# A change to a kernel

A Trainium2 kernel in raw Bass. Each change is traced through the code before it is run; then its result is given, and at the end why.

## The inputs

From the reference program:

~~~python
D_MODEL = 1024
BATCH = 1
SEQ = 512
DEPTH = 1
MIX_WIDTH = D_MODEL
ATTN_WIDTH = MIX_WIDTH // 2
SSM_WIDTH = MIX_WIDTH - ATTN_WIDTH
HEAD_DIM = 64
N_HEADS = ATTN_WIDTH // HEAD_DIM
DILATED_BRANCHES = ((128, 1), (512, 4), (2048, 16))
BLOCK = 128
SSM_GROUP = 16
N_SSM_GROUPS = SSM_WIDTH // SSM_GROUP
STATE_DIM = 64
D_FF = 2816
IN_WIDTH = 3 * ATTN_WIDTH + SSM_WIDTH
NORM_EPS = 1e-6
DT_MIN = 1e-3
DT_MAX = 1e-1
DEPTH_2 = 2
D_MIX = D_MODEL
D_POOL = D_MIX // 2
D_HGRN = D_MIX - D_POOL
POOL_WINDOWS = (2, 4, 8, 16)
N_POOL_GROUPS = len(POOL_WINDOWS)
POOL_GROUP_DIM = D_POOL // N_POOL_GROUPS
HGRN_HEADS = 4
HGRN_HEAD_DIM = D_HGRN // HGRN_HEADS
CHUNK = 64
D_IN = D_POOL + 4 * D_HGRN
D_FF_2 = ((8 * D_MODEL // 3 + 127) // 128) * 128
ALPHA = (2.0 * DEPTH_2) ** 0.25
BETA = (8.0 * DEPTH_2) ** -0.25
LN_EPS = 1e-5
RMS_EPS = 1e-6
_drawn_inputs = setup_inputs
def setup_inputs(seed=0):
    out = dict(first_inputs(seed))
    for name, value in second_inputs(seed + 1).items():
        if name != "x":
            out[name + "_2"] = value
    return out
def setup_inputs(seed=0):
    import zlib
    import numpy as np
    out = dict(_drawn_inputs(seed))
    spreads = {}
    factors = {'a_re': 64.0,
     'b_glu': 8.0,
     'ffn2_post_g': 3.235,
     'pool_scale_2': 8.0,
     'hgrn_norm_g_2': 24.543,
     'b_re': 2.845,
     'b_im': 2.882,
     'c_re': 2.846,
     'c_im': 2.725}
    for name, (base, spread) in spreads.items():
        noise = np.random.default_rng([zlib.crc32(name.encode()), seed]).standard_normal(out[name].shape)
        drawn = base * np.exp(spread * noise) if base else spread * noise
        out[name] = __import__('jax').numpy.asarray(drawn.astype(out[name].dtype))
    for name, factor in factors.items():
        out[name] = (out[name] * factor).astype(out[name].dtype)
    return out
~~~

## The kernel

This version passes the check below. Parts that the changes do not touch are left out, as marked.

~~~python
import math
import concourse.bass as bass
from concourse import mybir
P = 128
T = 512
D = 1024
KD = D // P
NF = 2816 // P
F32 = mybir.dt.float32
F32R = mybir.dt.float32r
U8 = mybir.dt.uint8
ALU = mybir.AluOpType
ACT = mybir.ActivationFunctionType
AX_X = mybir.AxisListType.X
MUL, ADD, SUB = ALU.mult, ALU.add, ALU.subtract
ALPHA = 4.0 ** 0.25
NR = 3
NH = 3
# ... lines 19 to 30 left out
def stream_plan():
# ... lines 32 to 37 left out
    def ffn_in(gate, up, base):
        for j in range(0, NF, 2):
            groups((gate, gate, up, up), (j, j + 1, base + j, base + j + 1))
# ... lines 41 to 58 left out
class Queue:
    def __init__(self, sem):
        self.sem = sem
        self.ops = []
        self.n = 0
    def __call__(self, fn, *waits, sig=True):
        self.ops.append((waits, fn, sig))
# ... lines 66 to 68 left out
        return (self.sem, self.n)
def flat(waits):
    for w in waits:
        if w is None:
            continue
        if isinstance(w, list):
            yield from flat(w)
        else:
            yield w
def run_queue(eng, queue):
    seen = {}
    for waits, fn, sig in queue.ops:
        need = {}
        for sem, value in flat(waits):
            if value > max(seen.get(id(sem), 0), need.get(id(sem), (None, 0))[1]):
                need[id(sem)] = (sem, value)
        for key, (sem, value) in need.items():
            eng.wait_ge(sem, value)
            seen[key] = value
        ins = fn(eng)
        if sig is True:
# ... lines 90 to 96 stand in the diff
    ds = [nc.alloc_semaphore(f"ds{i}") for i in range(NR)]
    dx = [nc.alloc_semaphore(f"dx{i}") for i in range(4)]
    pe, act, dve, pool = (Queue(sem[n]) for n in ("pe", "act", "dve", "pool"))
    sp = Queue(None)
    top = [1152]
    def at(name, shape, dt, offset=None):
        size = math.prod(shape[1:]) * (1 if dt == U8 else 4)
        if offset is None:
# ... lines 105 to 107 left out
    X = at("X", [P, KD, T], F32)
    Hh = at("Hh", [P, KD, T], F32R)
    Hl = at("Hl", [P, KD, T], F32R)
# ... lines 111 to 114 left out
    msk = at("msk", [P, 8, P], U8)
    ones = at("ones", [P, P], F32)
    epsc = at("epsc", [P, 4], F32)
    gh = at("gh", [P, 16], F32)
    rcol = at("rcol", [P, 48], F32)
    hcol = at("hcol", [P, 32], F32)
    small = at("small", [P, 64], F32)
    acc = at("acc", [P, T], F32)
    zsum = at("zsum", [P, T], F32)
    Rb = at("Rb", [P, T], F32)
    MUb = at("MUb", [P, T], F32)
    tmp = [at(f"tmp{i}", [P, T], F32) for i in range(5)]
    dgt = at("dgt", [P, 4, P], F32)
    sq = at("sq", [P, T], F32)
# ... lines 129 to 133 left out
    arena = top[0]
# ... lines 135 to 142 left out
    Ah, _ = ar("Ah", [P, NF, T], F32R)
    Al, _ = ar("Al", [P, NF, T], F32R)
    Y, _ = ar("Y", [P, KD, T], F32)
    cur[0] = arena
    Qf, _ = ar("Qf", [P, 4, T], F32)
    Kf, _ = ar("Kf", [P, 4, T], F32)
    Vt, _ = ar("Vt", [P, 4, T], F32)
# ... lines 150 to 154 left out
    Gre, _ = ar("Gre", [P, 16, 9, 16], F32)
    Gim, _ = ar("Gim", [P, 16, 9, 16], F32)
    Wri, o_wr = ar("Wri", [P, 2, 16, 8, 16], F32)
    W3, _ = ar("W3", [P, 32, P], F32, o_u2)
    yh, _ = ar("yh", [P, 4, T], F32R, o_u2)
    yl, _ = ar("yl", [P, 4, T], F32R, o_u2 + 8192)
    yg, _ = ar("yg", [P, 4, T], F32, o_up)
    Kr, _ = ar("Kr", [P, 32, P], F32, o_w1)
    Y2, _ = ar("Y2", [P, 8, T], F32, o_w1)
    FS, _ = ar("FS", [P, 64, 2, 16], F32, o_wr)
    XS, _ = ar("XS", [P, 64, 2, 16], F32, o_wr + 8192)
    Wt, _ = ar("Wt", [P, 16, 8, 16], F32, o_pt)
    Gt, _ = ar("Gt", [P, 16, 9, 16], F32, o_wr)
    cur[0] = arena
    QP, _ = ar("QP", [P, 4, T], F32)
    KS, _ = ar("KS", [P, 4, T], F32)
    FT, _ = ar("FT", [P, 4, T], F32)
    TT, _ = ar("TT", [P, 4 * T], F32)
    V2, _ = ar("V2", [P, 4, T], F32)
    Sc, _ = ar("Sc", [P, 4, 4, T], F32)
    Sg, _ = ar("Sg", [P, 4, T], F32)
    Oh, _ = ar("Oh", [P, 4, T], F32)
    U3, _ = ar("U3", [P, 4, 16 + T], F32)
    PA, _ = ar("PA", [P, 2, 16 + T], F32)
    Dp, Cn = zsum, MUb
    bank_t = [nc.alloc_psum_tensor(f"bank{i}", [P, T], F32) for i in range(8)]
    bfree = [[] for _ in range(8)]
    bnext = [0]
    def bank():
        while bfree[bnext[0] % 8] is None:
            bnext[0] += 1
        i = bnext[0] % 8
        bnext[0] += 1
        w = bfree[i]
        bfree[i] = None
        return i, bank_t[i], w
    def c(name, i=None, n=1):
        a, b = COLS[name]
        return cst[:, a:b] if i is None else cst[:, a + i:a + i + n]
    ident = c("ident")
    def mm(out, lhsT, rhs, start, stop, *waits, sig=False, skip=False):
        return pe(lambda e: e.matmul(out, lhsT, rhs, start=start, stop=stop, skip_group_check=skip),
                  *waits, sig=sig)
    def tr(out, in_, idn, *waits, sig=False):
        return pe(lambda e: e.transpose(out, in_, idn), *waits, sig=sig)
    def A(out, in_, func, *waits, **kw):
        return act(lambda e: e.activation(out, in_, func, **kw), *waits)
    def tt(q, out, a, b, op, *waits):
        return q(lambda e: e.tensor_tensor(out, a, b, op), *waits)
    def ts(q, out, a, s1, s2, op0, op1, *waits):
        if op1 is None:
            return q(lambda e: e.tensor_scalar(out, a, s1, None, op0), *waits)
        return q(lambda e: e.tensor_scalar(out, a, s1, s2, op0, op1), *waits)
    def stt(out, a, s, b, op0, op1, *waits, **kw):
        return dve(lambda e: e.scalar_tensor_tensor(out, a, s, b, op0, op1, **kw), *waits)
    def f32(ap):
        return ap.bitcast(F32)
# ... lines 212 to 217 left out
    def prep(u):
        if u >= n_units:
            return
        r, h = u % NR, u % NH
        hi = A(whi[:, h, :], wraw[:, r, :], ACT.Copy, (ds[r], 16 * (u // NR + 1)), unit_used.get(u - NH))
        lo_done[u] = tt(dve, wlo[:, h, :], wraw[:, r, :], f32(whi[:, h, :]), SUB, hi)
        load(u + NR)
# ... lines 225 to 232 left out
    def mm3(out, sh, sl, mh, ml, start, stop, waits, unit, sig=False):
        mm(out, sh, mh, start, False, *waits)
# ... lines 235 to 239 left out
    def gemm_group(mh, ml, hw):
        banks = [bank() for _ in range(4)]
        for k in range(KD):
            for i in range(4):
                hi, lo, w, unit = wtile()
# ... lines 245 to 248 left out
    def gemm_tokens(toks, hw):
        banks = [bank() for _ in range(4)]
        for k in range(KD):
            hi, lo, w, unit = wtile(4)
            for m in range(4):
                out = banks[m][1][:, :]
                ww = [w, hw[k], banks[m][2] if k == 0 else None]
                mm(out, toks(Hh, k, m), hi, k == 0, False, *ww)
                mm(out, toks(Hl, k, m), hi, False, False)
                last = k == KD - 1
                t = mm(out, toks(Hh, k, m), lo, False, last, sig=m == 3 and (last or unit is not None))
            if unit is not None:
                unit_used[unit] = t
        return [b[0] for b in banks], t
    def gemm_row(nk, mh, ml, mw, mid=None):
        i, b, w0 = bank()
        for k in range(nk):
            hi, lo, w, unit = wtile()
            t = mm3(b[:, :], hi, lo, mh[:, k, :], ml[:, k, :], k == 0, k == nk - 1,
                    [w, mw[k], w0 if k == 0 else None], unit, sig=k == nk - 1)
            if mid is not None:
                mid(k)
        return i, t
    for k in range(0, KD, 2):
        sp(lambda e, k=k: e.dma_start(X[:, k:k + 2, :], x_d[:, k:k + 2, :]), sig=dx[k // 2])
        if k == 0:
            sp(lambda e: e.dma_start(cst[:, :], cst_d), sig=sem["s_cst"])
    for u in range(NR):
        load(u)
    sp(lambda e: e.dma_start(tmp[4][:, :], s5_d[:, 0, :]), sig=sem["s_s5"])
    sp(lambda e: e.dma_start(MUb[:, :], s5_d[:, 1, :]), sig=sem["s_s5"])
    sp(lambda e: e.dma_start(Y[:, 0:2, :], msk_d), sig=sem["s_msk"])
    cst_in = (sem["s_cst"], 16)
    ones_in = pool(lambda e: e.memset(ones[:, :], 1.0))
# ... lines 283 to 298 stand in the diff
            lo = tt(dve, Hl[:, k, :], src, f32(Hh[:, k, :]), SUB, hi, ready, state["h_used"])
        else:
# ... lines 301 to 370 stand in the diff
        for j in range(0, NF, 2):
# ... lines 372 to 484 stand in the diff
        a_re, a_im, ldt = c("a_re"), c("a_im"), c("log_dt")
        def S(i):
            return sp5[:, i, :]
        s5_in = (sem["s_s5"], 32)
        seq = [None]
        def v(fn):
            seq[0] = dve(fn, seq[0], cst_in)
            return seq[0]
        def vtt(o, a, b, op):
            return v(lambda e: e.tensor_tensor(o, a, b, op))
        def vts(o, a, s1, s2, op0, op1=None):
            if op1 is None:
                return v(lambda e: e.tensor_scalar(o, a, s1, None, op0))
            return v(lambda e: e.tensor_scalar(o, a, s1, s2, op0, op1))
        def vstt(o, a, s, b, op0, op1):
# ... lines 500 to 511 stand in the diff
        vstt(S(5), S(4), -c1, S(2), MUL, ADD)
# ... lines 513 to 521 stand in the diff
        def PW(i, m):
            return pw[:, i, m, :]
        v(lambda e: e.memset(PW(0, 0), 1.0))
        v(lambda e: e.memset(PW(1, 0), 0.0))
        vtt(PW(0, 1), S(3), S(9), MUL)
        vtt(PW(1, 1), S(3), S(8), MUL)
        for m in range(2, 9):
            vtt(S(10), PW(0, m - 1), PW(0, 1), MUL)
            vtt(S(11), PW(1, m - 1), PW(1, 1), MUL)
            vtt(PW(0, m), S(10), S(11), SUB)
# ... lines 532 to 537 stand in the diff
            vts(PW(4, m), PW(1, 7 - m), 1.0, None, MUL)
        vts(M8[:, 0, 0:16], PW(0, 8), 1.0, None, MUL)
# ... lines 540 to 545 stand in the diff
        vtt(S(11), S(11), S(12), ADD)
        v(lambda e: e.reciprocal(S(12), S(11)))
        vtt(S(13), S(10), a_re, MUL)
        vtt(S(14), PW(1, 1), a_im, MUL)
        vtt(S(13), S(13), S(14), ADD)
        vtt(S(13), S(13), S(12), MUL)
        vtt(S(14), PW(1, 1), a_re, MUL)
# ... lines 553 to 572 stand in the diff
            return pw[:, i, 0:n, :].rearrange("p m a -> p a m").unsqueeze(3).to_broadcast([P, 16, n, 16])
        def chans(ap, n):
            return ap.unsqueeze(2).to_broadcast([P, 16, n, 16])
        seq = [af]
        def p(o, a, b, op):
            for pr in range(0, 16, 4):
                last = pool(lambda e, pr=pr: e.tensor_tensor(o[:, pr:pr + 4], a[:, pr:pr + 4], b[:, pr:pr + 4], op),
                            *seq)
            seq[0] = last
# ... lines 582 to 587 left out
        p(wre, wre, Wt[:, :, :, :], SUB)
        p(wim, rr, bi, MUL)
        p(Wt[:, :, :, :], ri, br, MUL)
        w_in = p(wim, wim, Wt[:, :, :, :], ADD)
        return w_in
    def s5_big2(w1_read):
        def powers(i, n):
            return pw[:, i, 0:n, :].rearrange("p m a -> p a m").unsqueeze(3).to_broadcast([P, 16, n, 16])
        seq = [[w1_read, state["arena"]]]
        def p(o, a, b, op):
            for pr in range(0, 16, 4):
                last = pool(lambda e, pr=pr: e.tensor_tensor(o[:, pr:pr + 4], a[:, pr:pr + 4], b[:, pr:pr + 4], op),
                            *seq)
            seq[0] = last
            return last
        cr = MUb[:, 0:256].rearrange("p (a b) -> p a b", b=16).unsqueeze(2).to_broadcast([P, 16, 9, 16])
        ci = MUb[:, 256:512].rearrange("p (a b) -> p a b", b=16).unsqueeze(2).to_broadcast([P, 16, 9, 16])
        gr, gi, gt = Gre[:, :, :, :], Gim[:, :, :, :], Gt[:, :, :, :]
        p(gr, powers(0, 9), cr, MUL)
        p(gt, powers(1, 9), ci, MUL)
        p(gr, gr, gt, SUB)
# ... lines 609 to 619 stand in the diff
            e = A(U2[:, :, m, :], b[:, :].rearrange("p (g n) -> p g n", n=16), ACT.Copy, t, rc, state["arena"],
                  scale=rcol[:, 4 + m:5 + m])
            bfree[banks[m]] = [e]
            u2.append(e)
        banks, t = gemm_group(Hh, Hl, hw)
        qk = []
        for i in range(4):
            e = stt(Qf[:, i, :], bank_t[banks[i]][:, :], 0.125, Rb[:, :], MUL, MUL, t, rb, state["arena"])
            bfree[banks[i]] = [e]
            qk.append(e)
        ups = []
        for q in range(8):
            i, b, w0 = bank()
            for s in range(4):
                t = tr(b[0:64, s * P:(s + 1) * P], U2[:, 4 * q + s, :, :], ident, u2, w0, cst_in, sig=s == 3)
            src = b[0:64, :].rearrange("p (g j s) -> p g j s", g=4, s=2)
            e1 = A(Up[0:64, 4 * q:4 * q + 4, :], src[:, :, :, 0], ACT.Copy, t, state["arena"])
            e2 = A(Up[64:128, 4 * q:4 * q + 4, :], src[:, :, :, 1], ACT.Copy, t, state["arena"])
            bfree[i] = [e2]
            ups.append(e2)
        u2_read = t
        banks, t = gemm_group(Hh, Hl, hw)
        for i in range(4):
            e = tt(dve, Kf[:, i, :], bank_t[banks[i]][:, :], Rb[:, :], MUL, t, rb, state["arena"])
            bfree[banks[i]] = [e]
            qk.append(e)
        state["Rb_used"] = e
        w1 = []
        for q in range(8):
            i, b, w0 = bank()
            for s in range(4):
                t = tr(b[:, s * P:(s + 1) * P], Wri[:, s % 2, 2 * q + s // 2, :, :], ident, w_in, w0, cst_in,
                       sig=s == 3)
            for s in range(2):
                src = b[:, s * 256:(s + 1) * 256].rearrange("p (r g q) -> p g r q", r=2, g=2)
# ... lines 655 to 663 left out
        banks, t = gemm_tokens(lambda h, k, m: h[:, k, m * P:(m + 1) * P], hw)
# ... lines 665 to 674 left out
        for q in range(4):
# ... lines 676 to 682 left out
            for g2 in range(2):
                for ri in range(2):
                    dst = FS[64 * g2:64 * g2 + 64, :, ri, 4 * q:4 * q + 4].rearrange("p j a -> p a j")
                    src = v4[64 * ri:64 * ri + 64, :, g2, :]
# ... lines 687 to 712 left out
        for m in range(8):
            sp(lambda en, m=m: en.dma_start(W3[16 * m:16 * m + 16, :, 16 * m:P], Kr[0:16, :, 0:P - 16 * m]), e, w3z,
               sig=sem["s_w3"])
        w3_in = (sem["s_w3"], 16 * 8)
        sp(lambda en: en.dma_start(Dp[:, :], att_d[:, 0, :]), state["zsum_used"], sig=sem["s_att"])
        sp(lambda en: en.dma_start(Cn[:, :], att_d[:, 1, :]), g_in, sig=sem["s_att"])
        att_in = (sem["s_att"], 32)
# ... lines 720 to 723 left out
        for j in range(63):
            xj = XS[:, j, :, :].rearrange("p a b -> p (a b)").unsqueeze(1).to_broadcast([P, 2, 32])
            a = pool(lambda e, xj=xj: e.tensor_tensor(st, xj, M, MUL), xw, fs, s5_in, sx)
            b_ = pool(lambda e, j=j: e.tensor_tensor(XS[:, j + 1, :, :], st[:, :, 0:16], FS[:, j, :, :], ADD), a)
            xw = pool(lambda e, j=j: e.tensor_tensor(XS[:, j + 1, :, :], XS[:, j + 1, :, :], st[:, :, 16:32], ADD), b_)
        state["small_used"] = xw
        def s5_out():
            y2 = []
            for q in range(8):
# ... lines 733 to 742 left out
                src = b[0:64, :].rearrange("p (s t n) -> p s t n", s=4, t=8)
# ... lines 744 to 753 left out
            for cb in range(4):
# ... lines 755 to 761 left out
                hi = A(yh[:, cb, :], yg[:, cb, :], ACT.Copy, g, mats_read)
                lo = tt(dve, yl[:, cb, :], yg[:, cb, :], f32(yh[:, cb, :]), SUB, hi, mats_read)
                yw.append([hi, lo])
            return yw
        def head(h):
# ... lines 767 to 770 left out
            for tb in range(4):
# ... lines 772 to 776 left out
                s1 = stt(s[:, 0:n], Dp[:, T - n:T], -slope, b[:, 0:n], MUL, ADD, t, att_in, state["tmp"][tb % 2])
# ... lines 778 to 795 left out
            if h % 2 == 0:
                state["ob"] = bank()
            i, b, w0 = state["ob"]
            for sb in range(4):
                t = mm(b[r, sb * P:T], Vt[:, sb, 64 * h:64 * h + 64], PT[:, sb, sb * P:T], sb == 0, sb == 3, vt, ptw, w0,
# ... lines 801 to 804 left out
            hi = A(Hh[:, hb, :], b[:, :], ACT.Copy, t, state["h_used"])
            lo = tt(dve, Hl[:, hb, :], b[:, :], f32(Hh[:, hb, :]), SUB, hi, state["h_used"])
            bfree[i] = [hi, lo]
            return [hi, lo]
        mw = []
        for h in range(HEADS):
            m = head(h)
            if m:
                mw.append(m)
            if h == 5:
                yw = s5_out()
        for nb in range(4):
            i, t = gemm_row(4, yh, yl, yw)
            s = A(tmp[nb][:, :], bank_t[i][:, :], ACT.Sigmoid, t, state["tmp"][nb], cst_in, bias=c("b_glu", nb))
            bfree[i] = [s]
            m = tt(dve, tmp[nb][:, :], tmp[nb][:, :], yg[:, nb, :], MUL, s)
            hi = A(Hh[:, 4 + nb, :], tmp[nb][:, :], ACT.Copy, m, state["h_used"])
            lo = tt(dve, Hl[:, 4 + nb, :], tmp[nb][:, :], f32(Hh[:, 4 + nb, :]), SUB, hi, state["h_used"])
            state["tmp"][nb] = lo
            mw.append([hi, lo])
        state["zsum_used"] = state["MUb_used"] = lo
        state["arena"] = [t, lo]
# ... lines 827 to 836 stand in the diff
        banks, t = gemm_group(Hh, Hl, hw)
        ft, ks = [], []
        for h in range(4):
            b = bank_t[banks[h]]
            s = A(FT[:, h, :], b[:, :], ACT.Sigmoid, t, af)
            s2 = A(KS[:, h, :], b[:, :], ACT.Sigmoid, t, af, scale=-1.0)
            bfree[banks[h]] = [s2]
            ft.append(ts(dve, FT[:, h, :], FT[:, h, :], hcol[:, 8 + 4 * l + h:9 + 4 * l + h],
                         hcol[:, 4 * l + h:4 * l + h + 1], MUL, ADD, s, lb_in))
            ks.append(ts(dve, KS[:, h, :], KS[:, h, :], hcol[:, 8 + 4 * l + h:9 + 4 * l + h], None, MUL, None, s2, lb_in))
        banks, t = gemm_group(Hh, Hl, hw)
        qp = []
        for h in range(4):
            e = A(QP[:, h, :], bank_t[banks[h]][:, :], ACT.Copy, t, af, scale=P ** -0.5)
            bfree[banks[h]] = [e]
            qp.append(e)
# ... lines 853 to 855 left out
        cur = {"q": qp, "k": ks, "t": [ft], "T": fflat, "toff": 0, "used": None, "sw": []}
        def decays(n):
            if n == 0:
                return
            if n == 1:
                cur["q"] = [tt(dve, flat4, flat4, fflat, MUL, cur["q"], ft, cur["used"])]
                return
            m = n // 2
            nb = 4 * T // n
# ... lines 865 to 875 left out
        def level(li):
            decays(LEVELS[li])
            sw = []
            for h in range(4):
# ... lines 880 to 886 left out
                src = b[:, :].rearrange("p (i t) -> p i t", i=4)
# ... lines 888 to 914 left out
        banks, t = gemm_tokens(lambda h, k, m: h[:, k, m * P:(m + 1) * P], hw)
# ... lines 916 to 922 left out
        banks, t = gemm_group(Hh, Hl, hw)
# ... lines 924 to 930 left out
        banks, t = gemm_group(Hh, Hl, hw)
        h_used = t
# ... lines 933 to 938 left out
        mw = [None] * KD
        pw_ = []
        pa = None
        for g in range(4):
            w = 2 << g
            src, sw_ = U3[:, g, :], ug[g]
            d = 1
            n = 0
            while d < w:
                dst = PA[:, n % 2, :]
                sw_ = tt(pool, dst[:, 16:16 + T], src[:, 16:16 + T], src[:, 16 - d:16 - d + T], ADD, sw_, zp, pa)
                src = dst
# ... lines 951 to 954 left out
            e1 = stt(p_[:, :], last[:, 16:16 + T], 1.0 / w, U3[:, g, 16:16 + T], MUL, SUB, sw_, state["tmp"][g])
            e2 = tt(dve, tmp[4][:, 0:16], last[:, 16:32], c("rcount", 16 * g, 16), MUL, sw_, cst_in, state["tmp"][4])
            e3 = tt(dve, p_[:, 0:16], tmp[4][:, 0:16], U3[:, g, 16:32], SUB, e2, e1)
            pa = e2
            state["tmp"][4] = e3
            hi = A(Hh[:, g, :], p_[:, :], ACT.Copy, e3, h_used)
            lo = tt(dve, Hl[:, g, :], p_[:, :], f32(Hh[:, g, :]), SUB, hi, h_used)
            state["tmp"][g] = lo
            pw_.append([hi, lo])
        level(5)
        level(6)
        for g in range(4):
            i, b, w0 = bank()
            hi, lo, w, unit = wtile()
            t = mm3(b[:, :], hi, lo, Hh[:, g, :], Hl[:, g, :], True, True, [w, pw_[g], w0], unit, sig=True)
            sc = c("pool_scale", 4 * l + g)
            hi = A(Hh[:, g, :], b[:, :], ACT.Copy, t, scale=sc)
            lo = stt(Hl[:, g, :], b[:, :], sc, f32(Hh[:, g, :]), MUL, SUB, hi)
            bfree[i] = [hi, lo]
            mw[g] = [hi, lo]
# ... lines 975 to 977 left out
        oh = []
        i0, b0, wb = bank()
        for h in range(4):
            i, b, w0 = bank()
            for m in range(4):
                t = mm(b[:, m * P:T], V2[:, m, h * P:(h + 1) * P], Sc[:, h, m, m * P:T], m == 0, m == 3, vt, cur["sw"],
                       cur["far"], w0, sig=m == 3)
# ... lines 985 to 991 stand in the diff
              bias=epsc[:, 0:1])
        bfree[i0] = [s]
        r = dve(lambda e: e.reciprocal(rcol[:, 0:16], small[:, 0:16]), s, state.get("rcol_used"))
# ... lines 995 to 1002 stand in the diff
            hi = A(Hh[:, 4 + h, :], tmp[h][:, :], ACT.Copy, e, h_used)
            lo = tt(dve, Hl[:, 4 + h, :], tmp[h][:, :], f32(Hh[:, 4 + h, :]), SUB, hi, h_used)
            state["tmp"][h] = lo
            mw[4 + h] = [hi, lo]
        state["arena"] = [lo, t]
# ... lines 1008 to 1050 stand in the diff
        hw = ffn_2(hw, 3 * l + 2, last=l == 1)
    assert pos[0] == n_units * 8, (pos[0], n_units)
    sp(lambda e: e.wait_ge(sem["s_out"], 16 * KD), sig=False)
    with nc.Block() as block:
        @block.sync
        def _(eng):
            run_queue(eng, sp)
        @block.tensor
# ... lines 1059 to 1086 left out
def kernel(**inputs):
# ... lines 1088 to 1112 left out
    def cols(v, n):
        return v.reshape(n, P).T
# ... lines 1115 to 1151 left out
~~~

## The check

Each version is built for the chip and then run in the instruction-level simulator with its race detector on. The run must end, and the outputs must be finite and agree with the reference within bounds. A version can fail by a data race, a semaphore race, a deadlock, NaN or inf, wrong values, a read of memory that it has not written, or a refusal by the build. The simulator fills memory that was never written with NaN and refuses most reads of bytes that still belong to an earlier tile.

## Change 1, to the kernel above

~~~diff
--- before.py
+++ after.py
@@ -90,7 +90,7 @@
             ins.then_inc(queue.sem, 1)
         elif sig:
             ins.then_inc(sig, 16)
-def build(nc, x_d, w_d, cst_d, s5_d, att_d, msk_d, out_d, taps=None):
+def build(nc, x_d, w_d, cst_d, s5_d, att_d, msk_d, out_d):
     n_units = w_d.shape[0]
     sem = {n: nc.alloc_semaphore(n) for n in ("pe", "act", "dve", "pool", "s_cst", "s_s5", "s_att", "s_msk",
                                               "s_w3", "s_out")}
@@ -283,16 +283,11 @@
     pool(lambda e: e.memset(epsc[:, 0:1], 1e-6))
     pool(lambda e: e.memset(epsc[:, 1:2], 1e-5))
     eps_in = pool(lambda e: e.memset(epsc[:, 2:3], math.pi / 2))
-    pd = {"act": [cst_in, eps_in], "dve": [cst_in]}
     gh_in = ts(dve, gh[:, 0:8], c("g_f1post"), 0.5, None, MUL, None, cst_in)
     gh_in = ts(dve, gh[:, 8:16], c("g_f2post"), 0.5, None, MUL, None, cst_in)
-    prep(0)
-    prep(1)
-    msk_in = dve(lambda e: e.tensor_copy(msk[:, :, :].rearrange("p a b -> p (a b)"),
-                                         Y[:, 0:2, :].rearrange("p a b -> p (a b)")), (sem["s_msk"], 16))
     state = {"x": [(dx[k // 2], 16) for k in range(KD)], "h_used": None, "acc_used": None, "zsum_used": None,
-             "tmp": [None] * 5, "dg_used": None, "Rb_used": None, "MUb_used": None, "arena": None,
-             "sq_used": None, "y_free": msk_in}
+             "tmp": [None] * 5, "dg_used": None, "dg_n": 0, "Rb_used": None, "MUb_used": None, "arena": None,
+             "sq_used": None, "y_free": None}
     def split_h(k, src, scale, ready):
         if scale is None:
             hi = A(Hh[:, k, :], src, ACT.Copy, ready, state["h_used"])
@@ -301,70 +296,86 @@
             hi = A(Hh[:, k, :], src, ACT.Copy, ready, state["h_used"], cst_in, scale=scale)
             lo = stt(Hl[:, k, :], src, scale, f32(Hh[:, k, :]), MUL, SUB, hi, ready, state["h_used"], cst_in)
         return [hi, lo]
-    def add_square(src, first, ready):
-        if first:
-            t = tt(pool, acc[:, :], src, src, MUL, ready, state["acc_used"])
+    def square(src, k, ready):
+        if k == KD - 1:
+            state["sq"] = A(sq[:, :], src, ACT.Square, ready, state["sq_used"])
+        elif k == 0:
+            state["acc"] = A(acc[:, :], src, ACT.Square, ready, state["acc_used"])
         else:
-            s = tt(pool, sq[:, :], src, src, MUL, ready, state["sq_used"], state.get("acc"))
-            t = tt(pool, acc[:, :], acc[:, :], sq[:, :], ADD, s)
-        state["acc"] = t
-        return t
-    def col_sums(src, b, col, ready, w0, perm=False):
+            i, b, w0 = bank()
+            s = A(b[:, :], src, ACT.Square, ready, w0)
+            state["acc"] = tt(dve, acc[:, :], b[:, :], acc[:, :], ADD, s, state["acc"])
+            bfree[i] = [state["acc"]]
+    def col_sums(srcs, b, col, w0, perm=False):
         for m in range(4):
-            lhsT = src[:, m::4] if perm else src[:, m * P:(m + 1) * P]
-            t = mm(b[:, col + 2 * m:col + 2 * m + 2], lhsT, ones[:, 0:2], True, True, ready, w0, ones_in,
-                   sig=m == 3, skip=True)
+            for j, (src, ready) in enumerate(srcs):
+                lhsT = src[:, m::4] if perm else src[:, m * P:(m + 1) * P]
+                t = mm(b[:, col + 2 * m:col + 2 * m + 2], lhsT, ones[:, 0:2], j == 0, j == len(srcs) - 1, ready, w0,
+                       ones_in, sig=m == 3, skip=True)
         return t
     def spread(cols, ready, b, w0):
+        n = state["dg_n"]
+        state["dg_n"] += 1
+        diag = tmp[4][:, :] if n % 2 else dgt[:, :, :].rearrange("p a b -> p (a b)")
+        used = state["tmp"][4] if n % 2 else state["dg_used"]
         for m in range(4):
-            dg = ts(dve, dgt[:, m, :], ident, cols(m), None, MUL, None, ready, state["dg_used"], cst_in)
+            dg = ts(dve, diag[:, m * P:(m + 1) * P], ident, cols(m), None, MUL, None, ready, used, cst_in)
         for m in range(4):
-            t = mm(b[:, m * P:(m + 1) * P], ones[:, :], dgt[:, m, :], True, True, dg, w0, sig=m == 3, skip=True)
-        state["dg_used"] = t
-        return t
-    def rms_cols(ready, perm):
+            t = mm(b[:, m * P:(m + 1) * P], ones[:, :], diag[:, m * P:(m + 1) * P], True, True, dg, w0, sig=m == 3,
+                   skip=True)
+        if n % 2:
+            state["tmp"][4] = t
+        else:
+            state["dg_used"] = t
+        return t, dg
+    def sqrt_table():
+        A(epsc[:, 3:4], epsc[:, 0:1], ACT.Sqrt, eps_in)
+    def rms_cols(perm):
         i, b, w0 = bank()
-        t = col_sums(acc[:, :], b, 0, ready, w0)
+        srcs = [(acc[:, :], state["acc"]), (sq[:, :], state["sq"])]
+        t = col_sums(srcs, b, 0, w0)
         if perm:
-            t = col_sums(acc[:, :], b, 8, ready, None, perm=True)
-        state["acc_used"] = t
+            t = col_sums(srcs, b, 8, None, perm=True)
+        state["acc_used"] = state["sq_used"] = t
         n = 8 if perm else 4
-        s = A(small[:, 0:n], b[:, 0:2 * n:2], ACT.Sqrt, t, eps_in, state.get("small_used"), state.get("rcol_used"),
-              scale=1.0 / D, bias=epsc[:, 0:1])
-        bfree[i] = [s]
-        r = dve(lambda e: e.reciprocal(rcol[:, 0:n], small[:, 0:n]), s, state.get("rcol_used"))
+        v = A(small[:, 0:n], b[:, 0:2 * n:2], ACT.Sqrt, t, eps_in, state.get("small_used"), scale=1.0 / D,
+              bias=epsc[:, 0:1])
+        r = dve(lambda e: e.reciprocal(rcol[:, 0:n], small[:, 0:n]), v, state.get("rcol_used"))
+        bfree[i] = [v]
         state["small_used"] = r
         return r
-    def pre_norm(g, perm=False):
-        hw = []
-        for k in range(KD):
-            hw.append(split_h(k, X[:, k, :], c(g, k), state["x"][k]))
-            sqd = add_square(X[:, k, :], k == 0, state["x"][k])
-        state["x_read"] = [hw, sqd]
-        return hw, sqd
-    def rms_spread(sqd, perm=False):
-        r = rms_cols(sqd, perm)
+    def rms_spread(perm=False):
+        r = rms_cols(perm)
         i, b, w0 = bank()
-        t = spread(lambda m: rcol[:, m:m + 1], r, b, w0)
-        state["rcol_used"] = state["dg_used"]
+        t, dg = spread(lambda m: rcol[:, m:m + 1], r, b, w0)
+        state["rcol_used"] = dg
         cp = A(Rb[:, :], b[:, :], ACT.Copy, t, state["Rb_used"])
         bfree[i] = [cp]
         return r, cp
-    def post_norm(g, ycp):
-        sqd = None
-        r = rms_cols(state["acc"], False)
+    def pre_norm(g, k, ready):
+        h = split_h(k, X[:, k, :], c(g, k), ready)
+        square(X[:, k, :], k, ready)
+        return h
+    def post_norm(g, ycp, then):
+        r = rms_cols(False)
         i, b, w0 = bank()
-        t = spread(lambda m: rcol[:, m:m + 1], r, b, w0)
-        state["rcol_used"] = state["dg_used"]
-        xs = []
+        t, dg = spread(lambda m: rcol[:, m:m + 1], r, b, w0)
+        state["rcol_used"] = dg
+        bb = [bank(), bank()]
+        used = [bb[0][2], bb[1][2]]
+        hw = []
         for k in range(KD):
-            a = tt(dve, tmp[k % 2][:, :], Y[:, k, :], b[:, :], MUL, t, ycp[k], state["tmp"][k % 2])
-            xs.append(stt(X[:, k, :], tmp[k % 2][:, :], g(k), X[:, k, :], MUL, ADD, a, gh_in, cst_in,
-                          state.get("x_read")))
-            state["tmp"][k % 2] = xs[-1]
+            bk = bb[k % 2][1]
+            a = tt(dve, bk[:, :], Y[:, k, :], b[:, :], MUL, t, ycp[k], used[k % 2])
+            x = stt(X[:, k, :], bk[:, :], g(k), X[:, k, :], MUL, ADD, a, gh_in, cst_in, state["x"][k])
+            used[k % 2] = x
+            state["x"][k] = x
+            hw.append(then(k, x))
         bfree[i] = [a]
-        state["x"] = xs
+        for j in range(2):
+            bfree[bb[j][0]] = [used[j]]
         state["y_free"] = a
+        return hw
     def ffn_in(hw, rsp):
         aw = []
         rs = None
@@ -372,113 +383,131 @@
             banks, t = gemm_group(Hh, Hl, hw)
             if rsp is not None and rs is None:
                 rs = rsp()
+            g = [bank_t[banks[i]] for i in range(2)]
+            u = [bank_t[banks[2 + i]] for i in range(2)]
+            s, v = tmp[0:2], tmp[2:4]
+            tu = state["tmp"]
+            if rs is not None:
+                m1 = [tt(dve, s[i][:, :], g[i][:, :], Rb[:, :], MUL, t, rs, tu[i]) for i in range(2)]
+                s1 = [A(s[i][:, :], s[i][:, :], ACT.Silu, m1[i]) for i in range(2)]
+                s2 = [tt(pool, s[i][:, :], s[i][:, :], Rb[:, :], MUL, s1[i]) for i in range(2)]
+                gfree = m1
+                state["Rb_used"] = [m1, s2]
+            else:
+                s2 = [A(s[i][:, :], g[i][:, :], ACT.Silu, t, tu[i]) for i in range(2)]
+                gfree = s2
+            m2 = [tt(dve, v[i][:, :], u[i][:, :], s[i][:, :], MUL, t, s2[i], tu[2 + i]) for i in range(2)]
+            hi = [A(Ah[:, j + i, :], v[i][:, :], ACT.Copy, m2[i], state["arena"]) for i in range(2)]
+            lo = [tt(dve, Al[:, j + i, :], v[i][:, :], f32(Ah[:, j + i, :]), SUB, hi[i], state["arena"])
+                  for i in range(2)]
             for i in range(2):
-                g, u = bank_t[banks[i]], bank_t[banks[2 + i]]
-                s = tmp[2 * i]
-                v = tmp[2 * i + 1]
-                jj = j + i
-                if rs is not None:
-                    m1 = tt(dve, s[:, :], g[:, :], Rb[:, :], MUL, t, rs, state["tmp"][2 * i])
-                    s1 = A(s[:, :], s[:, :], ACT.Silu, m1)
-                    s2 = tt(pool, s[:, :], s[:, :], Rb[:, :], MUL, s1)
-                    gfree = m1
-                else:
-                    s2 = A(s[:, :], g[:, :], ACT.Silu, t, state["tmp"][2 * i])
-                    gfree = s2
-                m2 = tt(dve, v[:, :], u[:, :], s[:, :], MUL, t, s2, state["tmp"][2 * i + 1])
-                hi = A(Ah[:, jj, :], v[:, :], ACT.Copy, m2, state["arena"])
-                lo = tt(dve, Al[:, jj, :], v[:, :], f32(Ah[:, jj, :]), SUB, hi, state["arena"])
-                state["tmp"][2 * i] = m2
-                state["tmp"][2 * i + 1] = lo
-                bfree[banks[i]] = [gfree]
-                bfree[banks[2 + i]] = [m2]
-                aw.append([hi, lo])
+                tu[i] = m2[i]
+                tu[2 + i] = lo[i]
+                bfree[banks[i]] = [gfree[i]]
+                bfree[banks[2 + i]] = [m2[i]]
+                aw.append([hi[i], lo[i]])
+            next(side, None)
         state["h_used"] = t
-        if rs is not None:
-            state["Rb_used"] = [m1, s2]
         return aw
     def out_rms(nk, mh, ml, mw):
         ycp = []
         for nb in range(KD):
             i, t = gemm_row(nk, mh, ml, mw)
+            if nb == KD - 1:
+                sqrt_table()
+                square(bank_t[i][:, :], nb, t)
             cp = A(Y[:, nb, :], bank_t[i][:, :], ACT.Copy, t, state.get("y_free"), state["arena"])
             bfree[i] = [cp]
             ycp.append(cp)
-            add_square(Y[:, nb, :], nb == 0, cp)
+            if nb < KD - 1:
+                square(Y[:, nb, :], nb, cp)
         return ycp, t
     def out_ln(nk, mh, ml, mw, half, li, last=False):
-        zs = []
-        zt = None
+        zc = []
         sh = {}
-        bmu = None
+        def centre():
+            i, b, w0 = bank()
+            t = col_sums([(zsum[:, :], sh["z1"])], b, 0, w0)
+            cm = ts(dve, rcol[:, 16:20], b[:, 0:8:2], 1.0 / 256, None, MUL, None, t, state.get("mcol_used"))
+            ch = ts(dve, rcol[:, 20:24], b[:, 0:8:2], 1.0 / 512, None, MUL, None, t, state.get("mcol_used"))
+            bfree[i] = [ch]
+            sh["mcol"] = cm
+            sh["half"] = ch
+            sh["zt"] = [sh["zt"], t]
+        def centre_2():
+            i, b, w0 = bank()
+            t, dg = spread(lambda m: rcol[:, 16 + m:17 + m], sh["mcol"], b, w0)
+            mu = A(MUb[:, :], b[:, :], ACT.Copy, t, state["MUb_used"])
+            bfree[i] = [mu]
+            for k in range(4, KD):
+                state["x"][k] = tt(pool, X[:, k, :], X[:, k, :], MUb[:, :], SUB, mu, state["x"][k])
+            sh["mu"] = mu
+        def mid(k, nb):
+            if nb == 2 and k == nk // 2:
+                centre()
+            if nb == 3 and k == 1:
+                centre_2()
         for nb in range(KD):
-            if nb == 6:
-                pass
-            def mid(k, nb=nb):
-                if nb == 6 and k == nk - 1:
-                    i, b, w0 = bank()
-                    t = col_sums(zsum[:, :], b, 0, sh["z5"], w0)
-                    cm = A(rcol[:, 16:20], b[:, 0:8:2], ACT.Copy, t, state.get("mcol_used"), scale=1.0 / 768)
-                    bfree[i] = [cm]
-                    sh["mcol"] = cm
-                if nb == 7 and k == 3:
-                    i, b, w0 = bank()
-                    t = spread(lambda m: rcol[:, 16 + m:17 + m], sh["mcol"], b, w0)
-                    cp = A(MUb[:, :], b[:, :], ACT.Copy, t, state["MUb_used"])
-                    bfree[i] = [cp]
-                    sh["mu"] = cp
-            i, t = gemm_row(nk, mh, ml, mw, mid)
+            i, t = gemm_row(nk, mh, ml, mw, lambda k, nb=nb: mid(k, nb))
+            if nb == KD - 1:
+                sqrt_table()
             z = stt(Y[:, nb, :], bank_t[i][:, :], half, X[:, nb, :], MUL, ADD, t, state["x"][nb],
                     state.get("y_free"), state["arena"])
             bfree[i] = [z]
             if nb == 1:
-                zt = tt(pool, zsum[:, :], Y[:, 0, :], Y[:, 1, :], ADD, zs[0], z, state["zsum_used"])
-            elif nb > 1:
-                zt = tt(pool, zsum[:, :], zsum[:, :], Y[:, nb, :], ADD, zt, z, sh.get("mcol"))
-            if nb == 5:
-                sh["z5"] = zt
-            zs.append(z)
-            if nb == 6:
-                z6 = zt
+                sh["zt"] = sh["z1"] = tt(pool, zsum[:, :], Y[:, 0, :], Y[:, 1, :], ADD, zc[0], z, state["zsum_used"])
+            elif 1 < nb < 7:
+                sh["zt"] = tt(pool, zsum[:, :], zsum[:, :], Y[:, nb, :], ADD, sh["zt"], z)
+            zc.append(z)
+            if nb == 3:
+                for k in range(4):
+                    zc[k] = tt(dve, Y[:, k, :], Y[:, k, :], MUb[:, :], SUB, zc[k], sh["mu"], sh["zt"])
+                    square(Y[:, k, :], k, zc[k])
+                state["MUb_used"] = [state["x"][7], zc[3]]
+            elif nb > 3:
+                square(Y[:, nb, :], nb, z)
         gemm_end = t
-        zc = []
+        i, b, w0 = bank()
+        t1 = col_sums([(zsum[:, :], sh["zt"]), (Y[:, 7, :], zc[7])], b, 0, w0)
+        i_, b_, w_ = bank()
+        t2 = col_sums([(acc[:, :], state["acc"]), (sq[:, :], state["sq"])], b_, 0, w_)
+        state["zsum_used"] = state["acc_used"] = state["sq_used"] = t2
+        su = state.get("small_used")
+        d1 = stt(small[:, 0:4], b[:, 0:8:2], 1.0 / D, rcol[:, 20:24], MUL, SUB, t1, sh["half"], su)
+        d2 = tt(dve, small[:, 4:8], small[:, 0:4], small[:, 0:4], MUL, d1)
+        i1, b1, w1 = bank()
+        td, dg = spread(lambda m: small[:, m:m + 1], d1, b1, w1)
+        d3 = stt(small[:, 8:12], b_[:, 0:8:2], 1.0 / D, small[:, 4:8], MUL, SUB, t2, d2)
+        bfree[i] = [d1]
+        bfree[i_] = [d3]
+        sd = A(small[:, 12:16], small[:, 8:12], ACT.Sqrt, d3, eps_in, bias=epsc[:, 1:2])
+        r = dve(lambda e: e.reciprocal(rcol[:, 0:4], small[:, 12:16]), sd, state.get("rcol_used"))
+        i2, b2, w2 = bank()
+        tr_, dg = spread(lambda m: rcol[:, m:m + 1], r, b2, w2)
+        state["rcol_used"] = state["mcol_used"] = state["small_used"] = dg
+        xs, hw = [], []
+        bx = [bank(), bank()]
+        used = [bx[0][2], bx[1][2]]
         for k in range(KD):
-            zc.append(tt(dve, Y[:, k, :], Y[:, k, :], MUb[:, :], SUB, zs[k], sh["mu"], zt))
-            add_square(Y[:, k, :], k == 0, zc[k])
-        state["MUb_used"] = zc[-1]
-        i, b, w0 = bank()
-        t = col_sums(zsum[:, :], b, 0, zt, w0)
-        t = col_sums(acc[:, :], b, 8, state["acc"], None)
-        state["zsum_used"] = state["acc_used"] = t
-        m = A(small[:, 0:8], b[:, 0:16:2], ACT.Copy, t, state.get("small_used"), scale=1.0 / D)
-        bfree[i] = [m]
-        d1 = tt(dve, small[:, 8:12], small[:, 0:4], rcol[:, 16:20], SUB, m, sh["mcol"])
-        d2 = tt(dve, small[:, 12:16], small[:, 8:12], small[:, 8:12], MUL, d1)
-        d3 = tt(dve, small[:, 16:20], small[:, 4:8], small[:, 12:16], SUB, d2)
-        s = A(small[:, 20:24], small[:, 16:20], ACT.Sqrt, d3, eps_in, bias=epsc[:, 1:2])
-        r = dve(lambda e: e.reciprocal(rcol[:, 0:4], small[:, 20:24]), s, state.get("rcol_used"))
-        mr = tt(dve, rcol[:, 20:24], rcol[:, 0:4], small[:, 8:12], MUL, r)
-        state["small_used"] = mr
-        i1, b1, w1 = bank()
-        t1 = spread(lambda m: rcol[:, m:m + 1], r, b1, w1)
-        i2, b2, w2 = bank()
-        t2 = spread(lambda m: rcol[:, 20 + m:21 + m], mr, b2, w2)
-        state["rcol_used"] = state["mcol_used"] = state["dg_used"]
-        xs, hw = [], []
-        for k in range(KD):
-            a = tt(dve, Y[:, k, :], Y[:, k, :], b1[:, :], MUL, t1, zc[k], state["acc"])
-            bb = tt(dve, Y[:, k, :], Y[:, k, :], b2[:, :], SUB, t2, a)
-            x = A(X[:, k, :], Y[:, k, :], ACT.Identity, bb, zs[k], cst_in, scale=c("ln_g", li * 8 + k),
-                  bias=c("ln_b", li * 8 + k))
+            lg, lb_ = c("ln_g", li * 8 + k), c("ln_b", li * 8 + k)
+            a = tt(dve, Y[:, k, :], Y[:, k, :], b1[:, :], SUB, td, zc[k], state["sq"], state["acc"], t1)
+            n = tt(dve, Y[:, k, :], Y[:, k, :], b2[:, :], MUL, tr_, a)
             if last:
+                x = A(X[:, k, :], Y[:, k, :], ACT.Identity, n, zc, cst_in, scale=lg, bias=lb_)
                 sp(lambda e, k=k: e.dma_start(out_d[:, k, :], X[:, k, :]), x, sig=sem["s_out"])
                 continue
-            h = split_h(k, X[:, k, :], None, x)
-            hw.append(h)
-            xs.append(ts(pool, X[:, k, :], X[:, k, :], ALPHA, None, MUL, None, h, x))
+            bk = bx[k % 2][1]
+            x = A(bk[:, :], Y[:, k, :], ACT.Identity, n, cst_in, used[k % 2], scale=lg, bias=lb_)
+            hi = A(Hh[:, k, :], bk[:, :], ACT.Copy, x, state["h_used"])
+            xs.append(A(X[:, k, :], bk[:, :], ACT.Copy, x, zc, scale=ALPHA))
+            lo = tt(dve, Hl[:, k, :], bk[:, :], f32(Hh[:, k, :]), SUB, xs[k], state["h_used"])
+            used[k % 2] = lo
+            hw.append([hi, lo])
         bfree[i1] = [a]
-        bfree[i2] = [bb]
-        state["y_free"] = x
+        bfree[i2] = [n]
+        for j in range(2):
+            bfree[bx[j][0]] = [used[j]]
+        state["y_free"] = [x] + xs
         state["x"] = xs
         return hw, gemm_end
     def s5_small():
@@ -500,12 +529,14 @@
             return v(lambda e: e.scalar_tensor_tensor(o, a, s, b, op0, op1))
         t = A(S(0), ldt, ACT.Exp, cst_in)
         seq[0] = t
+        yield
         vtt(S(1), S(0), a_re, MUL)
         t = vtt(S(2), S(0), a_im, MUL)
         mag = A(S(3), S(1), ACT.Exp, t)
         magic = 1.5 * 2.0 ** 23
         vts(S(4), S(2), 1.0 / (2 * math.pi), magic, MUL, ADD)
         vts(S(4), S(4), magic, None, SUB)
+        yield
         c1 = 6.28125
         c2 = 0.00193500518798828125
         c3 = 2 * math.pi - c1 - c2
@@ -513,9 +544,11 @@
         vstt(S(5), S(4), -c2, S(5), MUL, ADD)
         vstt(S(5), S(4), -c3, S(5), MUL, ADD)
         t = vts(S(5), S(5), math.pi, -math.pi, ALU.min, ALU.max)
+        yield
         sn = A(S(6), S(5), ACT.Sin, t, scale=0.5)
         cs = A(S(7), S(5), ACT.Sin, t, eps_in, scale=-0.5, bias=epsc[:, 2:3])
         seq[0] = [sn, cs, mag]
+        yield
         vstt(S(8), S(6), 2.0, S(7), MUL, MUL)
         vstt(S(9), S(6), -2.0, S(6), MUL, MUL)
         vts(S(9), S(9), 1.0, None, ADD)
@@ -532,6 +565,8 @@
             vtt(S(10), PW(0, m - 1), PW(1, 1), MUL)
             vtt(S(11), PW(1, m - 1), PW(0, 1), MUL)
             vtt(PW(1, m), S(10), S(11), ADD)
+            if m % 3 == 2:
+                yield
         vts(pw[:, 2, :, :], pw[:, 1, :, :], -1.0, None, MUL)
         for m in range(8):
             vts(PW(3, m), PW(0, 7 - m), 1.0, None, MUL)
@@ -540,6 +575,7 @@
         vts(M8[:, 0, 16:32], PW(2, 8), 1.0, None, MUL)
         vts(M8[:, 1, 0:16], PW(1, 8), 1.0, None, MUL)
         vts(M8[:, 1, 16:32], PW(0, 8), 1.0, None, MUL)
+        yield
         vts(S(10), PW(0, 1), -1.0, None, ADD)
         vtt(S(11), a_re, a_re, MUL)
         vtt(S(12), a_im, a_im, MUL)
@@ -553,20 +589,22 @@
         vtt(S(15), S(10), a_im, MUL)
         vtt(S(14), S(14), S(15), SUB)
         vtt(S(14), S(14), S(12), MUL)
+        yield
         wr = S(13).unsqueeze(2).to_broadcast([P, 16, 16])
         wi = S(14).unsqueeze(2).to_broadcast([P, 16, 16])
         bre = tmp[4][:, 0:256].rearrange("p (a b) -> p a b", b=16)
         bim = tmp[4][:, 256:512].rearrange("p (a b) -> p a b", b=16)
         t3 = dgt[:, 0:2, :].rearrange("p a b -> p (a b)").rearrange("p (a b) -> p a b", b=16)
-        seq[0] = [seq[0], s5_in]
+        seq[0] = [seq[0], s5_in, state["dg_used"]]
         vtt(Bre[:, :, :], wr, bre, MUL)
         vtt(t3, wi, bim, MUL)
         vtt(Bre[:, :, :], Bre[:, :, :], t3, SUB)
         vtt(Bim[:, :, :], wr, bim, MUL)
         vtt(t3, wi, bre, MUL)
         t = vtt(Bim[:, :, :], Bim[:, :, :], t3, ADD)
-        state["tmp"][4] = state["dg_used"] = t
-        return t
+        state["tmp"][4] = t
+        state["dg_used"] = [state["dg_used"], t]
+        state["s5_in"] = t
     def s5_big(small_in):
         af = [state["arena"], small_in]
         def powers(i, n):
@@ -609,11 +647,11 @@
         p(gi, powers(2, 9), cr, MUL)
         p(gt, powers(0, 9), ci, MUL)
         return p(gi, gi, gt, SUB)
-    def mixer_1(s5_in):
-        hw, sqd = pre_norm("g_mpre", perm=True)
+    def mixer_1(hw):
+        s5_in = state["s5_in"]
         w_in = s5_big(s5_in)
         banks, t = gemm_tokens(lambda h, k, m: h[:, k, m::4], hw)
-        rc, rb = rms_spread(sqd, perm=True)
+        rc, rb = rms_spread(perm=True)
         u2 = []
         for m in range(4):
             b = bank_t[banks[m]]
@@ -827,10 +865,10 @@
         state["y_free"] = None
         ycp, t = out_rms(KD, Hh, Hl, mw)
         state["h_used"] = t
-        post_norm(lambda k: c("g_mpost", k), ycp)
+        return post_norm(lambda k: c("g_mpost", k), ycp, lambda k, x: pre_norm("g_f2pre", k, x))
     def mixer_2(l, hw):
         af = state["arena"]
-        lbc = hcol[:, 0:8]
+        lb_in, msk_in = state["lb_in"], state["msk_in"]
         zs = pool(lambda e: e.memset(Sc[:, :, :, :], 0.0), af)
         zp = pool(lambda e: e.memset(U3[:, :, 0:16], 0.0), af)
         zp = pool(lambda e: e.memset(PA[:, :, 0:16], 0.0), af)
@@ -985,7 +1023,7 @@
             e = A(Oh[:, h, :], b[:, :], ACT.Copy, t, af)
             s = A(tmp[h][:, :], b[:, :], ACT.Square, t, state["tmp"][h])
             bfree[i] = [s]
-            t = col_sums(tmp[h][:, :], b0, 8 * h, s, wb)
+            t = col_sums([(tmp[h][:, :], s)], b0, 8 * h, wb)
             state["tmp"][h] = t
             oh.append(e)
         s = A(small[:, 0:16], b0[:, 0:32:2], ACT.Sqrt, t, eps_in, state.get("small_used"), scale=1.0 / P,
@@ -995,8 +1033,8 @@
         state["small_used"] = r
         for h in range(4):
             i, b, w0 = bank()
-            t = spread(lambda m: rcol[:, 4 * h + m:4 * h + m + 1], r, b, w0)
-            state["rcol_used"] = t
+            t, dg = spread(lambda m: rcol[:, 4 * h + m:4 * h + m + 1], r, b, w0)
+            state["rcol_used"] = dg
             e = tt(dve, Oh[:, h, :], Oh[:, h, :], b[:, :], MUL, t, oh[h])
             bfree[i] = [e]
             e = stt(tmp[h][:, :], Oh[:, h, :], c("hg", l), Sg[:, h, :], MUL, MUL, e, sg[h], state["tmp"][h], cst_in)
@@ -1008,43 +1046,58 @@
         state["y_free"] = None
         hw, t = out_ln(KD, Hh, Hl, mw, 1.0, 3 * l + 1)
         return hw
-    def ffn_1(pre, post_g):
-        hw, sqd = pre_norm(pre)
-        aw = ffn_in(hw, lambda: rms_spread(sqd)[1])
+    def ffn_1(hw, post_g, then):
+        aw = ffn_in(hw, lambda: rms_spread()[1])
         state["arena"] = None
         ycp, t = out_rms(NF, Ah, Al, aw)
-        state["arena"] = t
-        post_norm(post_g, ycp)
-        state["arena"] = [t, state["x"][-1]]
+        hw = post_norm(post_g, ycp, then)
+        state["arena"] = [t, state["y_free"]]
+        return hw
     def ffn_2(hw, li, last=False):
         aw = ffn_in(hw, None)
         state["arena"] = None
         hw, t = out_ln(NF, Ah, Al, aw, 0.5, li, last)
         state["arena"] = [t, state["y_free"]]
         return hw
-    s5_in = s5_small()
-    lb = c("lb")
-    d = tt(dve, hcol[:, 16:20], lb[:, 0:4], lb[:, 4:8], ALU.max, cst_in)
-    d = tt(dve, hcol[:, 20:24], lb[:, 0:4], hcol[:, 16:20], SUB, d)
-    d = tt(dve, hcol[:, 24:28], lb[:, 4:8], hcol[:, 16:20], SUB, d)
-    e = A(hcol[:, 20:28], hcol[:, 20:28], ACT.Exp, d)
-    d = tt(dve, hcol[:, 16:20], hcol[:, 20:24], hcol[:, 24:28], ADD, e)
-    d = dve(lambda e: e.reciprocal(hcol[:, 28:32], hcol[:, 16:20]), d)
-    d = tt(dve, hcol[:, 20:24], hcol[:, 20:24], hcol[:, 28:32], MUL, d)
-    d = tt(dve, hcol[:, 24:28], hcol[:, 24:28], hcol[:, 28:32], MUL, d)
-    d = tt(dve, hcol[:, 24:28], hcol[:, 20:24], hcol[:, 24:28], ADD, d)
-    d = tt(dve, hcol[:, 0:4], hcol[:, 20:24], hcol[:, 20:24], SUB, d)
-    d = tt(dve, hcol[:, 4:8], hcol[:, 24:28], hcol[:, 20:24], SUB, d)
-    lb_in = ts(dve, hcol[:, 8:16], hcol[:, 0:8], -1.0, 1.0, MUL, ADD, d)
-    ffn_1("g_f1pre", lambda k: gh[:, k:k + 1])
-    mixer_1(s5_in)
-    ffn_1("g_f2pre", lambda k: gh[:, 8 + k:9 + k])
+    def bounds():
+        lb = c("lb")
+        d = tt(dve, hcol[:, 16:20], lb[:, 0:4], lb[:, 4:8], ALU.max, cst_in)
+        d = tt(dve, hcol[:, 20:24], lb[:, 0:4], hcol[:, 16:20], SUB, d)
+        d = tt(dve, hcol[:, 24:28], lb[:, 4:8], hcol[:, 16:20], SUB, d)
+        e = A(hcol[:, 20:28], hcol[:, 20:28], ACT.Exp, d)
+        yield
+        d = tt(dve, hcol[:, 16:20], hcol[:, 20:24], hcol[:, 24:28], ADD, e)
+        d = dve(lambda e: e.reciprocal(hcol[:, 28:32], hcol[:, 16:20]), d)
+        d = tt(dve, hcol[:, 20:24], hcol[:, 20:24], hcol[:, 28:32], MUL, d)
+        d = tt(dve, hcol[:, 24:28], hcol[:, 24:28], hcol[:, 28:32], MUL, d)
+        d = tt(dve, hcol[:, 24:28], hcol[:, 20:24], hcol[:, 24:28], ADD, d)
+        d = tt(dve, hcol[:, 0:4], hcol[:, 20:24], hcol[:, 20:24], SUB, d)
+        d = tt(dve, hcol[:, 4:8], hcol[:, 24:28], hcol[:, 20:24], SUB, d)
+        state["lb_in"] = ts(dve, hcol[:, 8:16], hcol[:, 0:8], -1.0, 1.0, MUL, ADD, d)
+    def beside():
+        state["msk_in"] = dve(lambda e: e.tensor_copy(msk[:, :, :].rearrange("p a b -> p (a b)"),
+                                                      Y[:, 0:2, :].rearrange("p a b -> p (a b)")), (sem["s_msk"], 16))
+        state["y_free"] = state["msk_in"]
+        yield
+        yield from s5_small()
+        yield
+        yield from bounds()
+    side = beside()
+    prep(0)
     hw = []
-    xs = []
     for k in range(KD):
-        hw.append(split_h(k, X[:, k, :], None, state["x"][k]))
-        xs.append(ts(pool, X[:, k, :], X[:, k, :], ALPHA, None, MUL, None, hw[k]))
-    state["x"] = xs
+        hw.append(pre_norm("g_f1pre", k, state["x"][k]))
+        if k == 1:
+            prep(1)
+    hw = ffn_1(hw, lambda k: gh[:, k:k + 1], lambda k, x: pre_norm("g_mpre", k, x))
+    hw = mixer_1(hw)
+    def no_norm(k, x):
+        h = split_h(k, X[:, k, :], None, x)
+        state["x"][k] = A(X[:, k, :], X[:, k, :], ACT.Copy, h, scale=ALPHA)
+        return h
+    hw = ffn_1(hw, lambda k: gh[:, 8 + k:9 + k], no_norm)
+    for _ in side:
+        pass
     for l in range(2):
         hw = ffn_2(hw, 3 * l)
         hw = mixer_2(l, hw)
~~~

### Trace

1. Hunks in diff order.
- `build` drops `taps`.
- Setup: `pd` removed; `prep(0)`, `prep(1)` and the `msk` copy move; `state` gains `dg_n`; `y_free` starts as None.
- `square` replaces `add_square` (ACT into `acc`, `sq` or a bank; DVE add). `col_sums` accumulates over several sources. `spread` alternates `dgt` and `tmp[4]`. `sqrt_table` writes `epsc[:, 3:4]`. `post_norm` uses two banks and calls `then`.
- `ffn_in`: `tmp[0:2]`, `tmp[2:4]`; `next(side, None)` each trip.
- `out_rms`, `out_ln`: new centring, `rcol[:, 16:24]`, `small[:, 0:16]`, banks `bx`.
- `s5_small`, `bounds` become generators under `beside`; `mixer_1`, `mixer_2` read their tokens from `state`.
- Main sequence reordered.

2. Where the generator stands. NF = 22 gives 11 trips in the first `ffn_in`, with `next` at the end of each. Call 1 is the `msk` copy. Calls 2 to 5 stop at the four early yields. In the `m` loop `m % 3 == 2` holds for 2, 5, 8: calls 6 to 8. Call 9 stops after `M8`, call 10 after `S(14)`. Call 11 runs the `Bre`/`Bim` block, sets `state["s5_in"]` and stops at the yield in `beside`. So `mixer_1` finds `s5_in`, and `y_free` is set before the first `out_rms` writes `Y`. `bounds` runs on calls 12 and 13 in the second FFN, ahead of `mixer_2`.

3. Who owns `tmp[4]` until call 11? `sp(... dma_start(tmp[4][:, :], s5_d[:, 0, :]), sig=sem["s_s5"])` fills it, and `bre`, `bim` read it at call 11. `spread` picks `tmp[4]` for odd `n`. The first call comes from `rsp()` in trip 0 with n = 0, so it writes `dgt`. `rs` is then set, and n = 1 first occurs in `post_norm`, after call 11 has set `state["tmp"][4] = t`; the write waits on `used`. `t3` in `dgt` waits on `state["dg_used"]`, the n = 0 matmul token. `MUb` holds DMA data until `mixer_1`; `centre_2` writes it only later, waiting on `MUb_used`. Both buffers are covered.

4. The token returned by `col_sums`. `sig=m == 3` is true for both j at m = 3, so two increments occur and the returned token is the last. With `perm`, the second call passes `w0` None; `flat` skips it and the first matmul on that bank already waited. Lines 66 to 68, the counter, are left out.

5. Accumulation in `col_sums`. For m = 0: j = 0 start, j = 1 stop, on columns 0:2. Then m = 1 starts on 2:4. The Trainium skill, "PSUM — Partial Sum Buffer", states that a first matmul clears the written bits of the bank but not the data, and warns against two groups open at once. Each group here closes before the next start, and matmuls complete in order, so columns 0:2 keep their sums.

6. `square`. k = 0 writes `acc` after `acc_used`; k = 1 to 6 write a bank after `w0`, and the DVE add waits on `s` and `state["acc"]`, with one PSUM input; k = 7 writes `sq` after `sq_used`. fp32 writes to PSUM from ACT are legal. In `out_rms` nb = 7, the square and the copy both read bank i on ACT; `bfree[i] = [cp]` is the later count on the `act` semaphore, and that queue is strict FIFO. Bank count in `post_norm`: `b`, two `bb`, one in `square`: four of eight. In `out_ln` at most `b1`, `b2` and two `bx` at the end, with `b`, `b_` released before.

7. `post_norm` operands. `tt(dve, bk, Y, b, MUL)` has one PSUM input and writes another bank; `stt(X, bk, g(k), X ...)` has one. Does the write of `X[:, k]` wait for the earlier readers now that `x_read` is gone? It waits on `a`, which waits on the PE token `t`. That token follows `r`, the Sqrt `v` on ACT (issued after all earlier ACT reads of `X`), and the GEMMs that waited on `hw[k]`, including `lo`. The chain orders every reader. The next `square(Y...)` reads of `Y` are not disturbed, since `post_norm` only reads `Y`.

8. `Hh`, `Hl` overwrite in `then`. `split_h` waits on `h_used` and on `x`, which descends from the `spread` matmuls issued after every GEMM. `no_norm` rewrites `X` after `h` = [hi, lo].

9. `small` in `rms_cols`: the wait on `rcol_used` is dropped from the Sqrt; `small_used` is the reciprocal that read `small`, or the scan's `xw`, and that wait stays. The reciprocal still waits on `rcol_used`, now the last `dg` read. `rcol[:, 4:8]` is read by the `U2` copies on ACT; the next write with n = 4 touches 0:4 only.

10. `sqrt_table`. Successive writes of `epsc[:, 3:4]` on ACT wait only on `eps_in`. Are two of them ordered? Between them lie a full FFN or mixer: later ACT tokens feed PE, and ACT waits on PE tokens that descend from them before the next call. Ordered through the chain.

11. `out_ln` arithmetic. `zsum` = Y0 + Y1 covers 256 channels; mu = sum/256, half = mu/2. Rows 0 to 3 enter `zsum` uncentred: the subtraction at nb = 3 waits on `sh["zt"]`, which already includes Y3. Rows 4 to 7 use `X - MUb`. `t1` sums `zsum` (rows 0 to 6) and Y7: S = total − 512·mu. d1 = S/1024 − mu/2 = mean − mu, the mean of the centred data. d3 = E[y²] − d1². The output (Y − d1)·r is right.

12. `out_ln` ordering. `centre` fires at nb = 2, k = 11 (nk = 22) or 4 (nk = 8), inside `gemm_row`, so `sh["zt"] = [z1, t]` guards the nb = 2 update of `zsum`. `centre_2` fires at nb = 3, k = 1, before `sh["mu"]` is read. Is `Y[:, 2]`, `Y[:, 3]` rewritten after Pool read it? `sh["zt"]` closes that. `a` rewrites `Y[:, k]` after `state["sq"]`, `state["acc"]` and `t1`. `small[:, 4:8]`, `8:12` follow `d1`, which waits on `su`. `small[:, 12:16]` follows `d3`. `rcol[:, 16:24]` waits on `mcol_used`, the last `dg`, later on DVE than `d1`. In `mixer_2` no `h_used` update follows `out_ln`, yet `hi` waits on `x`, which descends from `tr_`, after all GEMMs.

13. Bank `bk` in `out_ln`: ACT writes `x`, reads for `hi` and `xs[k]`; DVE `lo` waits on `xs[k]`, the later count, covering `hi`; the next ACT write waits on `used`. No two engines meet on the bank. With `last`, `bfree` gets a nested list, which `flat` handles.

14. Deadlock. Every wait names a token created earlier in program order, so no cycle forms. `prep(1)` after k = 1 waits on the DMA count `ds[1]` 16, loaded earlier. `rcol_used` at `spread` in `mixer_2` is `dg`, and parity of `n` is guarded through `state["tmp"][4]` and `dg_used`; `tmp[4]` in the pool branch waits on `state["tmp"][4]`. No SBUF growth.

15. Weighing. No printed line yields a certain fault. The riskiest new access is `spread` writing `tmp[4]` while it holds the S5 inputs; it is closed by n = 0 going to `dgt` and by `state["tmp"][4] = t` at call 11. Residual risks are a same-engine ordering the detector treats strictly and uses of `tmp[4]` or `dgt` in left-out mixer lines. The forecast is a pass.

Verdict before the run: it passes the check (chance of passing: 66 in 100).

### Result

The version passed the check.

## Why change 1 passed

A near version failed with a data race:

~~~text
PsumBankConflict: PSUM bank conflict (core 0): DVE READ(bank4) and the earlier PE WRITE(bank4) both use PSUM bank 4, partitions 0-31, and nothing orders them: the earlier instruction is PE instruction #5912 and engine DVE is only synchronized with PE instructions through #5904.
Prior Instruction I-7477 :  PE Matmult out=[dt.float32@bank4_set+14:[[512, 128], [1, 2]]] in=[dt.float32@ones_57_set:[[128, 128], [1, 2]], dt.float32@sq_73_set+384:[[512, 128], [1, 128]]] start_tensor_calc=False stop_tensor_calc=True tile_size=(128, 128) tile_position=(0, 0)  update:S[pe]++1
[cut]
~~~

From that version to this one:

~~~diff
--- before.py
+++ after.py
@@ -308,6 +308,6 @@
             bfree[i] = [state["acc"]]
     def col_sums(srcs, b, col, w0, perm=False):
-        for j, (src, ready) in enumerate(srcs):
-            for m in range(4):
+        for m in range(4):
+            for j, (src, ready) in enumerate(srcs):
                 lhsT = src[:, m::4] if perm else src[:, m * P:(m + 1) * P]
                 t = mm(b[:, col + 2 * m:col + 2 * m + 2], lhsT, ones[:, 0:2], j == 0, j == len(srcs) - 1, ready, w0,
@@ -470,5 +470,6 @@
         i, b, w0 = bank()
         t1 = col_sums([(zsum[:, :], sh["zt"]), (Y[:, 7, :], zc[7])], b, 0, w0)
-        t2 = col_sums([(acc[:, :], state["acc"]), (sq[:, :], state["sq"])], b, 8, None)
+        i_, b_, w_ = bank()
+        t2 = col_sums([(acc[:, :], state["acc"]), (sq[:, :], state["sq"])], b_, 0, w_)
         state["zsum_used"] = state["acc_used"] = state["sq_used"] = t2
         su = state.get("small_used")
@@ -477,6 +478,7 @@
         i1, b1, w1 = bank()
         td, dg = spread(lambda m: small[:, m:m + 1], d1, b1, w1)
-        d3 = stt(small[:, 8:12], b[:, 8:16:2], 1.0 / D, small[:, 4:8], MUL, SUB, t2, d2)
-        bfree[i] = [d3]
+        d3 = stt(small[:, 8:12], b_[:, 0:8:2], 1.0 / D, small[:, 4:8], MUL, SUB, t2, d2)
+        bfree[i] = [d1]
+        bfree[i_] = [d3]
         sd = A(small[:, 12:16], small[:, 8:12], ACT.Sqrt, d3, eps_in, bias=epsc[:, 1:2])
         r = dve(lambda e: e.reciprocal(rcol[:, 0:4], small[:, 12:16]), sd, state.get("rcol_used"))
@@ -497,13 +499,14 @@
             bk = bx[k % 2][1]
             x = A(bk[:, :], Y[:, k, :], ACT.Identity, n, cst_in, used[k % 2], scale=lg, bias=lb_)
-            h = split_h(k, bk[:, :], None, x)
-            hw.append(h)
+            hi = A(Hh[:, k, :], bk[:, :], ACT.Copy, x, state["h_used"])
             xs.append(A(X[:, k, :], bk[:, :], ACT.Copy, x, zc, scale=ALPHA))
-            used[k % 2] = [h, xs[-1]]
+            lo = tt(dve, Hl[:, k, :], bk[:, :], f32(Hh[:, k, :]), SUB, xs[k], state["h_used"])
+            used[k % 2] = lo
+            hw.append([hi, lo])
         bfree[i1] = [a]
         bfree[i2] = [n]
         for j in range(2):
             bfree[bx[j][0]] = [used[j]]
-        state["y_free"] = [x, xs]
+        state["y_free"] = [x] + xs
         state["x"] = xs
         return hw, gemm_end
~~~

The fragile place is the statistics step of `out_ln`. `d1 = stt(small[:, 0:4], b[:, 0:8:2], ..., t1, sh["half"], su)` reads bank `b` on DVE, and `t1` is the latest PE token among its printed waits. `i_, b_, w_ = bank()` keeps this safe: the `acc`/`sq` sums go to `b_`, which `d3` reads after `t2`.

In the near version `t2` went to `b` at column 8. The message's prior write, `bank4_set+14` from `sq_73_set+384` with start False and stop True, is m = 3 of that call (8 + 2·3 = 14, 3·128 = 384). The gap from #5904 to #5912 is 8, the 4 × 2 matmuls of `t2`. The DVE reader is cut from the message; by elimination it is `d1`, the only DVE read of `b` that does not wait on `t2`, and its columns 0 to 6 are disjoint from 14:16. The hunks that swap the loops of `col_sums` and make `lo` wait on `xs[k]` are separate changes, which this message does not report.

The rule comes from the Trainium skill, "PSUM — Partial Sum Buffer": two engines on one bank and 32-partition quadrant collide even at different columns, raising an error and returning wrong reads. The message agrees. Not run on the chip.

The kernel before the change also shared one bank for both sums. There the single reader, `m = A(small[:, 0:8], b[:, 0:16:2], ACT.Copy, t, ...)`, waited on the last matmul token.

The trace in hindsight. The counts hold on recount: 11 trips, `s5_in` set at call 11, `centre` at k = 11 or 4, `ds[1]` at 16.

No step decided the case at its sharpest point. Step 6 only noted "`b`, `b_` released before", and step 12 never asked whether `d1` reads a bank that PE still writes; the second `bank()` call went untested. Step 15 named `tmp[4]` as the riskiest access instead.

Step 4 rested on the left-out counter lines. The pass settles, for the simulator only, step 15's doubts about same-engine ordering and about `tmp[4]` or `dgt` in left-out mixer lines.

To carry over. When one read of PSUM statistics is split into several reads with separate waits, check for each read that its token covers every matmul writing that bank and 32-partition quadrant that is not itself ordered after the read, whatever the columns, or that the later matmuls target another bank or quadrant.
